# A change to a kernel

A Trainium2 kernel in Tile for eight cores. Each change is traced through the code before it is run; then its result is given, and at the end why.

## The inputs

From the reference program:

~~~python
D_MODEL = 1024
BATCH = 1
SEQ = 512
DEPTH = 1
D_MIX = D_MODEL
HEAD_DIM = 64
RWKV_HEADS = 6
D_RWKV = RWKV_HEADS * HEAD_DIM
DECAY_LORA = 64
AAA_LORA = 64
GATE_LORA = 128
RWKV_LNX_EPS = 64e-5
MOBA_HEADS = 6
D_MOBA = MOBA_HEADS * HEAD_DIM
MOBA_BLOCK = 256
MOBA_TOPK = 3
MOBA_QCHUNK = 32
GMLP_GROUPS = 4
D_GMLP = GMLP_GROUPS * HEAD_DIM
GMLP_CHUNK = 128
D_FF = ((8 * D_MODEL // 3 + 255) // 256) * 256
NORM_EPS = 1e-6
A_COLS = 3 * D_RWKV + DECAY_LORA + AAA_LORA + GATE_LORA
B_COLS = 3 * D_MOBA
C_COLS = 2 * D_GMLP
D_IN = A_COLS + B_COLS + C_COLS
kernel_name = "hymba_rwkv7_moba_gmlp_block"
_first_inputs = setup_float32
_narrow_inputs = setup_float32
~~~

The reference program's inputs, by name, type and shape, before any split over the cores:

~~~text
x: bfloat16 [1, 512, 1024]
pre_mix_g: bfloat16 [1, 1024]
w_in: bfloat16 [1, 1024, 3072]
rwkv_mu: bfloat16 [1, 1408]
rwkv_w0: bfloat16 [1, 384]
rwkv_w2: bfloat16 [1, 64, 384]
rwkv_a0: bfloat16 [1, 384]
rwkv_a2: bfloat16 [1, 64, 384]
rwkv_g2: bfloat16 [1, 128, 384]
rwkv_k_k: bfloat16 [1, 384]
rwkv_k_a: bfloat16 [1, 384]
rwkv_r_k: bfloat16 [1, 6, 64]
rwkv_lnx_g: bfloat16 [1, 384]
rwkv_lnx_b: bfloat16 [1, 384]
gmlp_ln_g: bfloat16 [1, 256]
gmlp_ln_b: bfloat16 [1, 256]
gmlp_w_s: bfloat16 [1, 4, 128, 128]
gmlp_b_s: bfloat16 [1, 4, 128]
w_out: bfloat16 [1, 1024, 1024]
post_mix_g: bfloat16 [1, 1024]
pre_ffn_g: bfloat16 [1, 1024]
w_ffn_in: bfloat16 [1, 1024, 5632]
w_ffn_out: bfloat16 [1, 2816, 1024]
post_ffn_g: bfloat16 [1, 1024]
~~~

## The kernel

This version passes the check below. Parts that the changes do not touch are left out, as marked.

~~~python
import math
from contextlib import ExitStack
import concourse.bass as bass
from concourse import mybir
BF = mybir.dt.bfloat16
F32 = mybir.dt.float32
AF = mybir.ActivationFunctionType
OP = mybir.AluOpType
AX = mybir.AxisListType
ALL = [list(range(8))]
def input_shard_spec():
    return {"w_ffn_out": (None, ("core_a", "core_b", "hbm"), None)}
def kernel(tc, ins, outs):
    nc = tc.nc
    V, S, P, T = nc.vector, nc.scalar, nc.gpsimd, nc.tensor
    with (
        ExitStack() as stack,
        tc.sbuf_pool(name="sb", bufs=1) as sb,
        tc.psum_pool(name="pa", bufs=3) as pa,
        tc.psum_pool(name="pb", bufs=2) as pb,
        tc.psum_pool(name="pd", bufs=1) as pd,
        tc.psum_pool(name="pc", bufs=2) as pc,
    ):
        def bank(pool, shape=None, dt=F32):
            return pool.tile(shape or [128, 512], dt, name="bank")
        def tl(name, shape, dt=BF, tag=None):
            return sb.tile(shape, dt, name=name, tag=tag or name)
# ... lines 28 to 36 left out
        ident = tl("ident", [128, 128])
        V.memset(ident[:], 1.0)
        P.affine_select(out=ident[:], in_=ident[:], pattern=[[-1, 128]], compare_op=OP.is_equal, fill=0.0, base=0, channel_multiplier=1)
        mhalf = tl("mhalf", [128, 4], F32)
        V.memset(mhalf[:], -0.5)
# ... lines 42 to 69 left out
        L = tl("L", [128, 4, 65], F32)
# ... lines 71 to 76 left out
        mu = ins["rwkv_mu"]
        def prow(eng, row, ap):
            n = ap.shape[0]
            eng.dma_start(
                out=prm[row : row + n, :].rearrange("p (a c) -> p a c", a=2),
                in_=ap.unsqueeze(1).broadcast_to([n, 2, 64]),
            )
# ... lines 84 to 95 left out
        def wcols(name, segs):
            width = sum(n for _, n in segs)
            t = tl(name, [128, 8, width])
            o = 0
            for start, n in segs:
                nc.sync.dma_start(
                    out=t[:, :, o : o + n],
                    in_=w_in[:, bass.ds(start, n)].rearrange("(k p) c -> p k c", p=128),
                )
                o += n
            return t
        w_k = wcols("w_k", [(384 + hd, 64)])
        w_r = wcols("w_r", [(0 + hd, 64)])
# ... lines 109 to 125 left out
        for o, start in enumerate([gm + 2560, gm + 2816, 2944 - gm]):
            nc.sync.dma_start(out=wg[:, :, 128 * o : 128 * o + 128], in_=w_in[:, bass.ds(start, 128)].rearrange("(k p) c -> p k c", p=128))
        def rsqrt(name, ss, scale, eps, n=1):
            t = tl(name, [128, n], F32)
            V.tensor_scalar(out=t[:], in0=ss, scalar1=scale, scalar2=eps, op0=OP.mult, op1=OP.add)
            r = tl(name + "r", [128, n], F32)
            P.tensor_tensor(out=r[:], in0=t[:], in1=mhalf[:, 0:n], op=OP.pow)
            return r
        gps = bank(pc, [128, 8], BF)
        T.transpose(gps[:], gcol[:], ident[0:8, 0:8])
        gpre = tl("gpre", [128, 8], F32)
        ssx = tl("ssx", [128, 4, 2], F32)
        sq = tl("sqs", [128, 1, 1024])
        rt = tl("rt", [128, 4], F32)
        ri = tl("ri", [128, 4], F32)
        hps = [[bank(pa), bank(pa), bank(pa), bank(pd)], None]
        def h_tile(i):
            if i == 2:
                hps[1] = [bank(pb), bank(pb), bank(pc), bank(pc)]
            dg = tl(f"dg{i}", [128, 128])
            V.tensor_scalar(out=dg[:], in0=ident[:], scalar1=ri[:, i : i + 1], scalar2=32.0, op0=OP.mult, op1=OP.mult)
            for k in range(8):
                o = 256 * (k % 2) + 128 * (i % 2)
                T.matmul(hps[i // 2][k // 2][:, o : o + 128], xs[i][:, 128 * k : 128 * k + 128], dg[:], start=True, stop=True)
        def h_evac(u):
            for j in range(4):
                src = hps[u][j][:].rearrange("p (k t) -> p k t", k=2)
                dst = hT[:, 2 * j : 2 * j + 2, 1 + 256 * u : 257 + 256 * u]
                if j % 2 == 0:
                    V.tensor_tensor(out=dst, in0=src, in1=gpre[:, 2 * j : 2 * j + 2].unsqueeze(2).broadcast_to([128, 2, 256]), op=OP.mult)
                else:
                    for k in range(2):
                        S.activation(out=dst[:, k], in_=src[:, k], func=AF.Copy, scale=gpre[:, 2 * j + k : 2 * j + k + 1])
        def square(i):
            S.activation(out=sq[:, 0, 0:400], in_=xs[i][:, 0:400], func=AF.Square, accum_out=ssx[:, i, 0:1])
            V.tensor_tensor_reduce(out=sq[:, 0, 400:1024], in0=xs[i][:, 400:1024], in1=xs[i][:, 400:1024], scale=1.0, scalar=0.0, op0=OP.mult, op1=OP.add, accum_out=ssx[:, i, 1:2])
        def rinv(i):
            V.tensor_scalar(out=rt[:, i : i + 1], in0=ssx[:, i, 0:1], scalar1=ssx[:, i, 1:2], scalar2=1024e-6, op0=OP.add, op1=OP.add)
            P.tensor_tensor(out=ri[:, i : i + 1], in0=rt[:, i : i + 1], in1=mhalf[:, 0:1], op=OP.pow)
# ... lines 165 to 167 left out
        mn8 = tl("mn8", [128, 64])
        i2 = tl("i2", [128, 64])
        with tc.manual_schedule(engines={mybir.EngineType.DVE, mybir.EngineType.Pool}):
            square(0)
# ... lines 172 to 184 left out
            h_evac(1)
            P.affine_select(out=tri[:, 0, :], in_=tri[:, 0, :], pattern=[[1, 128]], compare_op=OP.is_gt, fill=0.0, base=0, channel_multiplier=-1)
            P.affine_select(out=tri[:, 1, :], in_=tri[:, 1, :], pattern=[[1, 128]], compare_op=OP.is_ge, fill=0.0, base=0, channel_multiplier=-1)
            P.affine_select(out=low[:], in_=low[:], pattern=[[-1, 128]], compare_op=OP.is_gt, fill=0.0, base=0, channel_multiplier=1)
            b8v = blk8[:].rearrange("p (b j) -> p b j", j=8)
            P.affine_select(out=b8v, in_=b8v, pattern=[[-8, 16], [0, 8]], compare_op=OP.is_ge, fill=0.0, base=0, channel_multiplier=1)
            P.affine_select(out=b8v, in_=b8v, pattern=[[8, 16], [0, 8]], compare_op=OP.is_ge, fill=0.0, base=7, channel_multiplier=-1)
            P.affine_select(out=cbias[:], in_=cbias[:], pattern=[[-1, 128]], compare_op=OP.is_ge, fill=-1e30, base=0, channel_multiplier=1)
            for p in range(2):
                q = slice(64 * p, 64 * p + 64)
# ... lines 195 to 198 left out
                P.tensor_copy(out=m8[q, :], in_=blk8[q, q])
                P.tensor_copy(out=i2[q, :], in_=ident[q, q])
            P.tensor_scalar(out=mn8[:], in0=m8[:], scalar1=-1.0, scalar2=1.0, op0=OP.mult, op1=OP.add)
        gsel = tl("gsel", [128, 2], F32)
# ... lines 203 to 217 left out
        nc.sync.dma_start(out=wo[:, 6:8, :], in_=w_out[768:1024, :].rearrange("(r p) c -> p r c", p=128))
        xo = tl("xo", [128, 2, 256])
        for q in range(4):
            nc.sync.dma_start(
                out=xo[32 * q : 32 * q + 32, :, :],
                in_=x_in.rearrange("(a s) c -> s a c", a=2)[bass.ds(pid * 32, 32), :, 256 * q : 256 * q + 256],
            )
# ... lines 225 to 236 left out
        pps = bank(pc, [128, 32], BF)
        T.transpose(pps[:], prm[:], ident[0:32, 0:32])
        pcol = tl("pcol", [128, 32], F32)
        V.tensor_copy(out=pcol[:], in_=pps[:])
        V.memset(pcol[64:128, 2:3], 0.0)
        omu = tl("omu", [128, 6], F32)
        V.tensor_scalar(out=omu[:], in0=pcol[:, 0:6], scalar1=-1.0, scalar2=1.0, op0=OP.mult, op1=OP.add)
        half = tl("half", [128, 2], F32)
        V.tensor_scalar(out=half[:], in0=pcol[:, 6:8], scalar1=0.5, scalar2=None, op0=OP.mult)
        hka = tl("hka", [128, 2], F32)
        V.tensor_scalar(out=hka[:, 0:1], in0=pcol[:, 9:10], scalar1=0.5, scalar2=None, op0=OP.mult)
        V.tensor_scalar(out=hka[:, 1:2], in0=pcol[:, 9:10], scalar1=-0.5, scalar2=1.0, op0=OP.mult, op1=OP.add)
        k_k = pcol[:, 8:9]
        r_k = pcol[:, 10:11]
        def split_proj(w, cs, row):
            ps = bank(pa)
            for k in range(8):
                for e in range(2):
                    T.matmul(ps[64 * e : 64 * e + 64, 0:257], w[:, k, cs], hT[:, k, 256 * e : 256 * e + 257], start=(k == 0), stop=(k == 7))
            return ps
        def split_shift(ps, row):
            t = tl(f"sp{row}", [128, 256])
            S.activation(out=t[:], in_=ps[:, 1:257], func=AF.Copy, scale=omu[:, row : row + 1])
            o = tl(f"so{row}", [128, 256])
            V.scalar_tensor_tensor(out=o[:], in0=ps[:, 0:256], scalar=pcol[:, row : row + 1], in1=t[:], op0=OP.mult, op1=OP.add)
            return o
        def full_proj(pool, w, cs):
            ps = bank(pool)
            for k in range(8):
                T.matmul(ps[:], w[:, k, cs], hT[:, k, 1:513], start=(k == 0), stop=(k == 7))
            return ps
        def full_shift(ps, row):
            t = tl(f"fp{row}", [128, 512])
            S.activation(out=t[:], in_=ps[:], func=AF.Copy, scale=omu[:, row : row + 1])
            V.scalar_tensor_tensor(out=t[:, 1:512], in0=ps[:, 0:511], scalar=pcol[:, row : row + 1], in1=t[:, 1:512], op0=OP.mult, op1=OP.add)
            return t
        c64 = slice(0, 64)
        wps = split_proj(wl, c64, 3)
# ... lines 275 to 278 left out
        S.activation(out=thw[:], in_=wdx[:], func=AF.Tanh)
        kx = split_shift(kps, 1)
        sqk = tl("sqk", [128, 256])
        S.activation(out=sqk[:], in_=kx[:], func=AF.Square, scale=k_k)
        rps = split_proj(w_r, c64, 0)
        zps = bank(pc, [128, 256])
        for e in range(2):
            q = slice(64 * e, 64 * e + 64)
            T.matmul(zps[q, :], wa2[q, 0, :], thw[q, :], start=True, stop=True)
        adx = split_shift(adp, 4)
        nps = bank(pc, [128, 4])
        for f in range(2):
            T.matmul(nps[:, 2 * f : 2 * f + 2], sqk[:, 128 * f : 128 * f + 128], ones2[:], start=True, stop=True)
        nmx = tl("nmx", [128, 4], F32)
        V.tensor_scalar(out=nmx[:], in0=nps[:], scalar1=1e-24, scalar2=None, op0=OP.max)
        nri = tl("nri", [128, 4], F32)
        P.tensor_tensor(out=nri[:], in0=nmx[:], in1=mhalf[:], op=OP.pow)
        tz = tl("tz", [128, 256], F32)
        S.activation(out=tz[:], in_=zps[:], func=AF.Tanh, scale=0.5, bias=half[:, 0:1])
        hc = -0.5 * math.exp(-0.5)
        V.tensor_scalar(out=dz[:, :, 1:65], in0=tz[:].rearrange("p (c t) -> p c t", c=4), scalar1=hc, scalar2=hc, op0=OP.mult, op1=OP.add)
        V.tensor_tensor_scan(out=L[:].rearrange("p c t -> p (c t)"), data0=lmask[:].rearrange("p c t -> p (c t)"), data1=dz[:].rearrange("p c t -> p (c t)"), initial=0.0, op0=OP.mult, op1=OP.add)
# ... lines 301 to 303 left out
        for e in range(2):
            q = slice(64 * e, 64 * e + 64)
            T.matmul(aps[q, :], wa2[q, 1, :], adx[q, :], start=True, stop=True)
        ta = tl("ta", [128, 256])
        S.activation(out=ta[:], in_=aps[:], func=AF.Tanh, scale=0.5, bias=half[:, 1:2])
        eL = tl("eL", [128, 4, 65])
        S.activation(out=eL[:], in_=L[:], func=AF.Exp)
        emL = tl("emL", [128, 4, 64])
        S.activation(out=emL[:], in_=L[:, :, 1:65], func=AF.Exp, scale=-1.0)
        ndg = tl("ndg", [128, 4, 128])
        for c in range(4):
            V.tensor_scalar(out=ndg[:, c, :], in0=ident[:], scalar1=nri[:, c : c + 1], scalar2=None, op0=OP.mult)
        rb = bank(pc, [128, 256])
        for f in range(2):
# ... lines 318 to 321 left out
        V.tensor_scalar(out=f1[:], in0=ta[:], scalar1=hka[:, 0:1], scalar2=hka[:, 1:2], op0=OP.mult, op1=OP.add)
        kp = tl("kp", [128, 256])
        V.tensor_tensor(out=kp[:], in0=kx[:], in1=f1[:], op=OP.mult)
        ab = tl("ab", [128, 256])
        V.tensor_scalar(out=ab[:], in0=ta[:], scalar1=0.5, scalar2=0.5, op0=OP.mult, op1=OP.add)
        kkn = tl("kkn", [128, 256])
        V.scalar_tensor_tensor(out=kkn[:], in0=kx[:], scalar=k_k, in1=rb[:], op0=OP.mult, op1=OP.mult)
        bb = tl("bb", [128, 256])
        V.tensor_tensor(out=bb[:], in0=ab[:], in1=kkn[:], op=OP.mult)
        def v4(t):
            return t[:].rearrange("p (c t) -> p c t", c=4)
        XR = tl("XR", [128, 2, 2, 128])
        BT = tl("BT", [128, 2, 128])
        KT = tl("KT", [128, 2, 128])
        def q4(t):
            return t.rearrange("p h (q t) -> p h q t", q=2)
        def e4(t):
            return t.rearrange("p (h q) t -> p h q t", h=2)
        V.tensor_tensor(out=BT[:].rearrange("p h (q t) -> p (h q) t", q=2), in0=v4(bb), in1=emL[:], op=OP.mult)
        V.scalar_tensor_tensor(out=q4(XR[:, :, 0, :]), in0=e4(v4(kkn)), scalar=-1.0, in1=e4(eL[:, :, 0:64]), op0=OP.mult, op1=OP.mult)
        V.tensor_tensor(out=q4(XR[:, :, 1, :]), in0=e4(v4(rx)), in1=e4(eL[:, :, 1:65]), op=OP.mult)
# ... lines 343 to 350 left out
        def send(dst, src, **pat):
            sem = sems.pop()
            cc.remote_dma_broadcast_einops(dst, src, remote_sem=sem, **pat)
            cc.wait_inc(sem, 16, acquire=[dst])
        HP = [slice(0, 64), slice(64, 128)]
        GB = [tl(f"GB{e}", [128, 2, 2, 64]) for e in range(2)]
        GK = [tl(f"GK{e}", [128, 2, 2, 64]) for e in range(2)]
        A = [tl(f"A{e}", [128, 2, 64]) for e in range(2)]
        R = [tl(f"R{e}", [128, 2, 128]) for e in range(2)]
        bktok = tl("bktok", [128, 2, 4, 64])
        vtok = tl("vtok", [128, 4, 129])
        V.memset(vtok[:, :, 128:129], 1.0)
        V.tensor_tensor(out=KT[:].rearrange("p h (q t) -> p (h q) t", q=2), in0=v4(kp), in1=emL[:], op=OP.mult)
        pools = [pa, pb]
        def gram(dst, lt, e):
            ps = bank(pools[e], [128, 2, 2, 64])
            for h in range(2):
                for p in range(2):
                    T.matmul(ps[HP[p], h], lt[HP[e], h, HP[p]], XR[HP[e], h, :, HP[p]], start=True, stop=True)
            V.tensor_tensor(out=dst[e][:], in0=ps[:], in1=mgb[:], op=OP.mult)
        def gram_a(e):
            ps = bank(pools[e], [128, 2, 64])
            for h in range(2):
                for p in range(2):
                    T.matmul(ps[HP[p], h], XR[HP[e], h, 0, HP[p]], BT[HP[e], h, HP[p]], start=True, stop=True)
            V.tensor_tensor(out=A[e][:], in0=ps[:], in1=mlow[:], op=OP.mult)
        def shared_transposes():
            eLC = tl("eLC", [128, 4], F32)
            for e in range(2):
                for p in range(2):
                    S.activation(out=eLC[HP[1 - p], 2 * e : 2 * e + 2], in_=L[HP[e], p::2, 64], func=AF.Exp)
            vx = full_shift(vps, 2)
            vtp = bank(pc, [128, 512], BF)
            for c in range(4):
                T.transpose(vtp[:, 128 * c : 128 * c + 128], vx[:, 128 * c : 128 * c + 128], ident[:])
            S.activation(out=vtok[:, :, 0:128], in_=vtp[:].rearrange("p (c j) -> p c j", c=4), func=AF.Copy)
            tps = bank(pc, [128, 2, 3, 128], BF)
            for f in range(2):
                T.transpose(tps[:, f, 0, :], XR[:, f, 0, :], ident[:])
                T.transpose(tps[:, f, 1, :], BT[:, f, :], ident[:])
                T.transpose(tps[:, f, 2, :], KT[:, f, :], ident[:])
            for e in range(2):
                S.activation(out=R[e][:, :, 64:128], in_=tps[:, :, 0, 64 * e : 64 * e + 64], func=AF.Copy)
            for j in range(2):
                S.activation(
                    out=bktok[:, j].rearrange("p (e h) c -> p h e c", e=2),
                    in_=tps[:, :, 1 + j, :].rearrange("p h (e c) -> p h e c", e=2),
                    func=AF.Copy,
                )
            return eLC
        def keys():
            yield
            gram(GK, KT, 0)
            gram(GK, KT, 1)
            yield
            key_part(0)
            key_part(1)
        def key_part(e):
            r1p = bank(pools[e], [128, 2, 64])
            for h in range(2):
                for p in range(2):
                    T.matmul(r1p[HP[p], h], GK[e][HP[p], h, 0, :], vtok[HP[p], 2 * e + h, 0:64], start=True, stop=True)
            S.activation(out=R[e][:, :, 0:64], in_=r1p[:], func=AF.Copy)
        qk = tl("qk", [64, 2, 512])
        yx = tl("yx", [128, 4, 128])
        def qk_proj():
            S.activation(out=qk[:, 0, :], in_=qps[0:64, :], func=AF.Copy)
            S.activation(out=qk[:, 1, :], in_=qps[64:128, :], func=AF.Copy)
        def moba(a):
            mx = tl(f"mx{a}", [128, 2], F32)
            for j in range(2):
                i = 2 * a + j
                n = 128 * (i + 1)
                ps = bank(pc)
                T.matmul(ps[:, 0:n], qk[:, 0, 128 * i : n], qk[:, 1, 0:n], start=True, stop=False)
                T.matmul(ps[:, 128 * i : n], ident[:], cbias[:], start=False, stop=True)
                V.tensor_reduce(out=mx[:, j : j + 1], in_=ps[:, 0:n], axis=AX.X, op=OP.max)
            nmax = tl(f"nmax{a}", [128, 2])
            V.tensor_scalar(out=nmax[:], in0=mx[:], scalar1=-1.0, scalar2=None, op0=OP.mult)
            yield
            mt = bank(pc, [2, 128], BF)
            T.transpose(mt[:], nmax[:], ident[:])
            nrow = tl(f"nrow{a}", [2, 2, 128])
            V.tensor_tensor(out=nrow[:], in0=mt[:].unsqueeze(1).broadcast_to([2, 2, 128]), in1=ident[0:2, 0:2].unsqueeze(2).broadcast_to([2, 2, 128]), op=OP.mult)
            nflat = nrow[:].rearrange("p i t -> p (i t)")
            yield
            pts = {}
            for u in range(a + 1):
                ps = bank(pc)
                o = 0
                for b in (2 * u, 2 * u + 1):
                    q0 = max(256 * a, 128 * b)
                    n = 256 * a + 256 - q0
                    T.matmul(ps[:, o : o + n], qk[:, 1, 128 * b : 128 * b + 128], qk[:, 0, q0 : q0 + n], start=True, stop=False)
                    T.matmul(ps[:, o : o + n], ones4[0:2, :], nflat[:, q0 - 256 * a : 256], start=False, stop=(u < a))
                    if u == a:
                        T.matmul(ps[:, o : o + 128], cbias[:], ident[:], start=False, stop=True)
                    pts[b] = (u, o - (q0 - 256 * a))
                    o += n
                pt = tl(f"pt{a}{u}", [128, o])
                S.activation(out=pt[:], in_=ps[:, 0:o], func=AF.Exp, scale=0.125)
                for b in (2 * u, 2 * u + 1):
                    pts[b] = (pt, pts[b][1])
                yield
            mo = bank(pc, [128, 2, 65])
            for j in range(2):
                i = 2 * a + j
                for b in range(i + 1):
                    pt, o = pts[b]
                    T.matmul(mo[:, j, :], pt[:, o + 128 * j : o + 128 * j + 128], vtok[:, b, 64:129], start=(b == 0), stop=(b == i))
            rec = tl(f"rec{a}", [128, 2], F32)
            V.reciprocal(out=rec[:], in_=mo[:, :, 64])
            V.tensor_tensor(out=yx[:, 2 * a : 2 * a + 2, 64:128], in0=mo[:, :, 0:64], in1=rec[:].unsqueeze(2).broadcast_to([128, 2, 64]), op=OP.mult)
            yield
        P.affine_select(out=wsp[:], in_=wsp[:], pattern=[[0, 2], [-1, 128]], compare_op=OP.is_ge, fill=0.0, base=0, channel_multiplier=1)
        snd2 = tl("snd2", [128, 8, 32])
        def gmlp():
            wtp = bank(pd, [128, 2, 128], BF)
            for g in range(2):
                T.transpose(wtp[:, g, :], wsp[:, g, :], ident[:])
            wst = tl("wst", [128, 2, 128])
            S.activation(out=wst[:], in_=wtp[:], func=AF.Copy)
            yield
            gp = bank(pd)
# ... lines 475 to 483 left out
            ga = tl("ga", [128, 384], F32)
            S.activation(out=ga[:], in_=ps, func=AF.Square)
            V.tensor_scalar(out=ga[:], in0=ga[:], scalar1=0.044715, scalar2=1.0, op0=OP.mult, op1=OP.add)
            yield
            V.tensor_tensor(out=ga[:], in0=ps, in1=ga[:], op=OP.mult)
            S.activation(out=ga[:], in_=ga[:], func=AF.Tanh, scale=math.sqrt(2.0 / math.pi))
            yield
            go2 = tl("go2", [128, 384], F32)
# ... lines 492 to 503 left out
            for e in range(2):
                T.matmul(gp[HP[e], 384:512], gvn[:, HP[e]], wst[:, e, :], start=True, stop=True)
            spa = tl("spa", [128, 128], F32)
            V.tensor_tensor(out=spa[:], in0=gp[:, 384:512], in1=bsp[:], op=OP.add)
            for h in range(2):
                V.scalar_tensor_tensor(out=snd2[:, 4 * h : 4 * h + 4, :].rearrange("p r t -> p (r t)"), in0=spa[:], scalar=gsel[:, h : h + 1], in1=go2[:, 256:384], op0=OP.mult, op1=OP.mult)
            yield
        gate = tl("gate", [128, 4, 64])
        G1 = tl("G1", [128, 4, 64])
        G2 = tl("G2", [128, 4, 64])
        def gating():
            ps = bank(pd)
            for k in range(8):
                T.matmul(ps[:], wl[:, k, 128:256], hT[:, k, 1:513], start=(k == 0), stop=(k == 7))
                yield
            l2 = full_shift(ps, 5)
            tg = tl("tg", [128, 512])
            S.activation(out=tg[:], in_=l2[:], func=AF.Tanh, scale=0.5)
            V.tensor_scalar(out=tg[:], in0=tg[:], scalar1=0.5, scalar2=0.5, op0=OP.mult, op1=OP.add)
            gp = bank(pc, [128, 256])
            for c in range(4):
                T.matmul(gp[:, 64 * c : 64 * c + 64], tg[:, 128 * c : 128 * c + 128], g2[:], start=True, stop=True)
            S.activation(out=gate[:], in_=gp[:].rearrange("p (c i) -> p c i", c=4), func=AF.Copy)
            rkk = tl("rkk", [128, 256])
            V.scalar_tensor_tensor(out=rkk[:], in0=rx[:], scalar=r_k, in1=kp[:], op0=OP.mult, op1=OP.mult)
            bp = bank(pc, [128, 2, 2])
            for f in range(2):
                T.matmul(bp[:, f, :], rkk[:, 128 * f : 128 * f + 128], ones2[:], start=True, stop=True)
            bon = tl("bon", [128, 4])
            V.tensor_copy(out=bon[:].rearrange("p (e f) -> p f e", e=2), in_=bp[:])
            P.tensor_tensor(out=G1[:], in0=gate[:], in1=lng[:, 0, :].unsqueeze(1).broadcast_to([128, 4, 64]), op=OP.mult)
            P.tensor_tensor(out=G2[:], in0=vtok[:, :, 0:64], in1=bon[:].unsqueeze(2).broadcast_to([128, 4, 64]), op=OP.mult)
            P.tensor_tensor(out=G2[:], in0=G2[:], in1=lng[:, 1, :].unsqueeze(1).broadcast_to([128, 4, 64]), op=OP.add)
            P.tensor_tensor(out=G2[:], in0=G2[:], in1=gate[:], op=OP.mult)
        J32 = tl("J32", [128, 4, 32], F32)
        selq = tl("selq", [4, 4, 32])
        J = J32[:].rearrange("p q t -> p (q t)")
        gains = tl("gains", [128, 3, 256], F32)
        s3 = tl("s3", [128, 2], F32)
        scr = tl("scr", [128, 2, 256])
        x1 = [tl(f"x1{a}", [128, 256], F32) for a in range(2)]
        def tail_constants():
            j32 = tl("j32", [128, 32], F32)
            V.tensor_reduce(out=j32[:], in_=ident[:].rearrange("p (q t) -> p t q", q=4), axis=AX.X, op=OP.add)
            V.tensor_copy(out=J32[:], in_=j32[:].unsqueeze(1).broadcast_to([128, 4, 32]))
            V.tensor_copy(out=selq[:], in_=ident[0:4, 0:4].unsqueeze(2).broadcast_to([4, 4, 32]))
            for j0, j1 in ((0, 2), (2, 3)):
                yield
                ps = bank(pd)
                n = 256 * (j1 - j0)
                T.matmul(ps[:, 0:n], selq[:].rearrange("p q t -> p (q t)"), grow[:, j0:j1, :].rearrange("p j c -> p (j c)"), start=True, stop=True)
                V.tensor_copy(out=gains[:, j0:j1, :].rearrange("p j c -> p (j c)"), in_=ps[:, 0:n])
            yield
            for a in range(2):
                S.activation(out=scr[:, a, :], in_=xo[:, a, :], func=AF.Square, accum_out=s3[:, a : a + 1])
            yield
        def b2(m):
            return m[:].unsqueeze(1).broadcast_to([128, 2, 64])
        def prod(name, e, l, r, eng, add=None, mask=None, w=64):
            ps = bank(pools[e], [128, 2, w])
            pe_add = add is not None and eng is S
            for h in range(2):
                for p in range(2):
                    q = HP[p]
                    T.matmul(ps[q, h], l[q, h, :], r[q, h, :], start=True, stop=not pe_add)
                    if pe_add:
                        T.matmul(ps[q, h], ident[q, q], add[q, h, :], start=False, stop=True)
            t = tl(f"{name}{e}", [128, 2, w])
            if mask is not None:
                V.tensor_tensor(out=t[:], in0=ps[:], in1=b2(mask), op=OP.mult)
            elif eng is S:
                S.activation(out=t[:], in_=ps[:], func=AF.Copy)
            elif add is not None:
                V.tensor_tensor(out=t[:], in0=ps[:], in1=add[:], op=OP.add)
            else:
                V.tensor_copy(out=t[:], in_=ps[:])
            return t
        def solve_low(e):
            Ae = A[e][:]
            ATe = GB[e][:, :, 0, :]
            A8 = tl(f"A8{e}", [128, 2, 64])
            A8T = tl(f"A8T{e}", [128, 2, 64])
            V.tensor_tensor(out=A8[:], in0=Ae, in1=b2(m8), op=OP.mult)
            V.tensor_tensor(out=A8T[:], in0=ATe, in1=b2(m8), op=OP.mult)
            A2 = prod("A2", e, A8T, A8, S)
            A2T = prod("A2T", e, A8, A8T, V)
            IA8 = tl(f"IA8{e}", [128, 2, 64])
            IA8T = tl(f"IA8T{e}", [128, 2, 64])
            V.tensor_tensor(out=IA8T[:], in0=A8T[:], in1=b2(i2), op=OP.add)
            V.tensor_tensor(out=IA8[:], in0=A8[:], in1=b2(i2), op=OP.add)
            yield
            W = prod("W", e, IA8T, A2, S, add=IA8)
            A4T = prod("A4T", e, A2, A2T, V)
            WT = prod("WT", e, A2, IA8T, V, add=IA8T)
            yield
            return prod("DT", e, W, A4T, V, add=WT)
        def solve_high(e, DT):
            Ae = A[e][:]
            N1T = prod("N1T", e, Ae, DT, V, mask=mn8)
            v0 = prod("v0", e, DT, R[e], S, w=128)
            yield
            N1 = prod("N1", e, DT, Ae, V, mask=mn8)
            yield
            v1 = prod("v1", e, N1T, v0, S, add=v0, w=128)
            N2T = prod("N2T", e, N1, N1T, V)
            yield
            N2 = prod("N2", e, N1T, N1, S)
            v2 = prod("v2", e, N2T, v1, S, add=v1, w=128)
            yield
            N4T = prod("N4T", e, N2, N2T, V)
            yield
            return prod("UQ", e, N4T, v2, S, add=v2, w=128)
        st = [None]
        RQs = [None, None]
        def states(e):
            U = UQ[e]
            mn = bank(pools[e], [128, 2, 128])
            for h in range(2):
                tt = 2 * e + h
                for p in range(2):
                    q = HP[p]
                    o = mn[q, h, 64:128]
                    T.matmul(o, bktok[q, 0, tt, :], U[q, h, 0:64], start=True, stop=False)
                    T.matmul(o, bktok[q, 1, tt, :], vtok[q, tt, 0:64], start=False, stop=True)
                    o = mn[q, h, 0:64]
                    T.matmul(o, U[q, h, 64:128], bktok[q, 0, tt, :], start=True, stop=False)
                    T.matmul(o, ident[q, q], ident[q, q], start=False, stop=True)
            MN = tl(f"MN{e}", [128, 2, 128])
            V.tensor_copy(out=MN[:], in_=mn[:])
            rq = bank(pools[e], [128, 2, 64])
            for h in range(2):
                for p in range(2):
                    q = HP[p]
                    T.matmul(rq[q, h], U[q, h, 64:128], GB[e][q, h, 1, :], start=True, stop=False)
                    T.matmul(rq[q, h], ident[:, HP[e]], XR[:, h, 1, q], start=False, stop=True)
            RQ = tl(f"RQ{e}", [128, 2, 64])
            S.activation(out=RQ[:], in_=rq[:], func=AF.Copy)
            RQs[e] = RQ
            yield
            for h in range(2):
                for p in range(2):
                    c = 4 * e + 2 * h + p
                    if c == 7:
                        break
                    q, qn = HP[p], HP[1 - p]
                    ps = bank(pools[e], [128, 64])
                    T.matmul(ps[qn], ident[q, q], MN[q, h, 64:128], start=True, stop=(c == 0))
                    if c:
                        T.matmul(ps[qn], MN[q, h, 0:64], st[c][q], start=False, stop=True)
                    sn = tl(f"st{c + 1}", [128, 64])
                    V.tensor_scalar(out=sn[qn], in0=ps[qn], scalar1=eLC[qn, 2 * e + h : 2 * e + h + 1], scalar2=None, op0=OP.mult)
                    st.append(sn)
                    yield
        snd = [tl(f"snd{a}", [128, 8, 32]) for a in range(2)]
        def outputs(e):
            U, RQ = UQ[e], RQs[e]
            y = bank(pools[e], [128, 2, 64])
            for h in range(2):
                for p in range(2):
                    c, q, o = 4 * e + 2 * h + p, HP[p], y[HP[p], h]
                    T.matmul(o, GB[e][q, h, 1, :], U[q, h, 0:64], start=True, stop=False)
                    T.matmul(o, GK[e][q, h, 1, :], vtok[q, 2 * e + h, 0:64], start=False, stop=(c == 0))
                    if c:
                        T.matmul(o, RQ[q, h], st[c][q], start=False, stop=True)
            bst = tl(f"ybst{e}", [128, 2, 6], F32)
            mv = tl(f"ymv{e}", [128, 2, 2], F32)
            for h in range(2):
                V.bn_stats(out=bst[:, h], in_=y[:, h])
            for h in range(2):
                V.bn_aggr(out=mv[:, h], in_=bst[:, h])
            yr = rsqrt(f"yrs{e}", mv[:, :, 1], 1.0, 64e-5, 2)
            yield
            yc = tl(f"yc{e}", [128, 2, 64])
            for h in range(2):
                V.tensor_scalar(out=yc[:, h], in0=y[:, h], scalar1=mv[:, h, 0:1], scalar2=yr[:, h : h + 1], op0=OP.subtract, op1=OP.mult)
            V.tensor_tensor(out=yc[:], in0=yc[:], in1=G1[:, 2 * e : 2 * e + 2], op=OP.mult)
            V.tensor_tensor(out=yx[:, 2 * e : 2 * e + 2, 0:64], in0=yc[:], in1=G2[:, 2 * e : 2 * e + 2], op=OP.add)
            yield
        def exchange(e):
            yt = bank(pools[e], [128, 2, 128], BF)
            for h in range(2):
                T.transpose(yt[:, h], yx[:, 2 * e + h, :], ident[:])
            V.tensor_copy(out=snd[e][:].rearrange("p r t -> p (r t)"), in_=yt[:].rearrange("p h t -> p (h t)"))
            send(rcv[e][:], snd[e][:], rearrange="R p S f -> S p R f")
        def post(a):
            mix = bank(pools[a], [128, 256])
            slots = [(rcv[a][:, k, :], k) for k in range(6)] + [(gmr[:, 4 * a + j, :], 6 + j % 2) for j in range(4)]
            for j, (lhs, k) in enumerate(slots):
                for q in range(4):
                    T.matmul(mix[32 * q : 32 * q + 32, :], lhs, wo[:, k, 256 * q : 256 * q + 256], start=(j == 0), stop=(j == 9), tile_position=(0, 32 * q))
            yield
            sa = tl(f"sa{a}", [128, 4], F32)
            mg = tl(f"mg{a}", [128, 256], F32)
            V.tensor_tensor(out=mg[:], in0=mix[:], in1=gains[:, 0, :], op=OP.mult)
            S.activation(out=scr[:, a, :], in_=mix[:], func=AF.Square, accum_out=sa[:, 0:1])
            sc2 = tl(f"sc2{a}", [128, 256])
            V.tensor_tensor_reduce(out=sc2[:], in0=mg[:], in1=xo[:, a, :], scale=2.0, scalar=0.0, op0=OP.mult, op1=OP.add, accum_out=sa[:, 1:2])
            S.activation(out=scr[:, a, :], in_=mg[:], func=AF.Square, accum_out=sa[:, 2:3])
            V.tensor_copy(out=sa[:, 3:4], in_=s3[:, a : a + 1])
            yield
            ps = bank(pools[a], [128, 4])
            T.matmul(ps[:], J, sa[:], start=True, stop=True)
            ss = tl(f"ss{a}", [128, 4], F32)
            V.tensor_copy(out=ss[:], in_=ps[:])
            rm = rsqrt(f"rm{a}", ss[:, 0:1], 1.0 / 1024, 1e-6)
            yield
            t1 = tl(f"t1{a}", [128, 1], F32)
            V.scalar_tensor_tensor(out=t1[:], in0=ss[:, 2:3], scalar=rm[:], in1=ss[:, 1:2], op0=OP.mult, op1=OP.add)
            t2 = tl(f"t2{a}", [128, 1], F32)
            V.scalar_tensor_tensor(out=t2[:], in0=t1[:], scalar=rm[:], in1=ss[:, 3:4], op0=OP.mult, op1=OP.add)
            r2 = rsqrt(f"r2{a}", t2[:], 1.0 / 1024, 1e-6)
            yield
            h2 = tl(f"h2{a}", [128, 256])
            V.scalar_tensor_tensor(out=x1[a][:], in0=mg[:], scalar=rm[:], in1=xo[:, a, :], op0=OP.mult, op1=OP.add)
            V.tensor_tensor(out=h2[:], in0=x1[a][:], in1=gains[:, 1, :], op=OP.mult)
            yield
            dg2 = tl(f"dg2{a}", [128, 128])
            V.tensor_scalar(out=dg2[:], in0=ident[:], scalar1=r2[:], scalar2=None, op0=OP.mult)
            hp2 = bank(pools[a], [128, 2, 4, 32])
            for b in range(2):
                T.matmul(hp2[:, b].rearrange("p q t -> p (q t)"), h2[:, 128 * b : 128 * b + 128], dg2[:], start=True, stop=True)
            hsn = tl(f"hsn{a}", [128, 2, 128])
            for b in range(2):
                src = hp2[:, b].rearrange("p q t -> p (q t)")
                if b:
                    V.tensor_copy(out=hsn[:, b], in_=src)
                else:
                    S.activation(out=hsn[:, b], in_=src, func=AF.Copy)
                send(hall[a][:, b], hsn[:, b], repeat="R p c -> S p R c")
            yield
        ov = outs[0][0].rearrange("(a r t) c -> a t r c", r=8, a=2)
        acts = [None, None]
        obs = [None, None]
        def ffn_in(a):
            act = acts[a] = tl(f"act{a}", [128, 3, 256])
            for m in range(3):
                n = 128 if m < 2 else 96
                ps = bank(pa, [128, 2, 256])
                for e in range(2):
                    for j in range(8):
                        b, q = j // 4, j % 4
                        T.matmul(ps[0:n, e, :], wf[:, 2 * q + b, e, 128 * m : 128 * m + n], hall[a][:, b, :, 32 * q : 32 * q + 32], start=(j == 0), stop=(j == 7))
                    if e == 0:
                        yield
                sg = tl(f"sg{a}{m}", [128, 256])
                S.activation(out=sg[0:n], in_=ps[0:n, 0, :], func=AF.Silu)
                V.tensor_tensor(out=act[0:n, m, :], in0=sg[0:n], in1=ps[0:n, 1, :], op=OP.mult)
                yield
        def ffn_out(a):
            act = acts[a]
            fs = tl(f"fs{a}", [128, 8, 256])
            banks = [bank(pool, [128, 2, 256]) for pool in (pc, pc, pa, pa)]
            for s, ms in ((0, (0, 1)), (0, (2,)), (1, (0, 1, 2))):
                for s2, ps in enumerate(banks):
                    tok = 32 * (2 * s2 + s)
                    for m in ms:
                        n = 128 if m < 2 else 96
                        for q in range(4):
                            T.matmul(ps[32 * q : 32 * q + 32, s, :], act[0:n, m, tok : tok + 32], wd[0:n, m, 256 * q : 256 * q + 256], start=(m == 0), stop=(m == 2), tile_position=(0, 32 * q))
                    if s:
                        if s2 % 2:
                            V.tensor_copy(out=fs[:, 2 * s2 : 2 * s2 + 2, :], in_=ps[:])
                        else:
                            S.activation(out=fs[:, 2 * s2 : 2 * s2 + 2, :], in_=ps[:], func=AF.Copy)
            send(fr[a][:], fs[:], rearrange="R p S f -> S p R f")
        def final(a):
            fp = bank(pb, [128, 256])
            for r in range(8):
                T.matmul(fp[:], ident[:], fr[a][:, r, :], start=(r == 0), stop=(r == 7))
            sf = tl(f"sf{a}", [128, 1], F32)
            S.activation(out=scr[:, a, :], in_=fp[:], func=AF.Square, accum_out=sf[:])
            fg = tl(f"fg{a}", [128, 256], F32)
            V.tensor_tensor(out=fg[:], in0=fp[:], in1=gains[:, 2, :], op=OP.mult)
            yield
            ps = bank(pb, [128, 1])
            T.matmul(ps[:], J, sf[:], start=True, stop=True)
            rf = rsqrt(f"rf{a}", ps[:], 1.0 / 1024, 1e-6)
            ob = tl(f"ob{a}", [128, 256])
            V.scalar_tensor_tensor(out=ob[:], in0=fg[:], scalar=rf[:], in1=x1[a][:], op0=OP.mult, op1=OP.add)
            obs[a] = ob
            yield
        def gather(a):
            send(oall[a][:], obs[a][:], repeat="R p c -> S p R c")
            for q in range(4):
                eng = nc.scalar if a and q % 2 else nc.sync
                eng.dma_start(out=ov[a, :, :, 256 * q : 256 * q + 256], in_=oall[a][32 * q : 32 * q + 32, :, :])
        def together(*gens):
            live, done = list(enumerate(gens)), {}
            while live:
                for k, g in list(live):
                    try:
                        next(g)
                    except StopIteration as r:
                        done[k] = r.value
                        live.remove((k, g))
            return [done[k] for k in range(len(gens))]
        for e in range(2):
            gram_a(e)
            gram(GB, BT, e)
        def go(order):
            for name in order.replace(" ", ""):
                next(G[name], None)
        gd = gating()
        G = dict(x=moba(0), m=gmlp(), c=tail_constants())
        def some(name, n):
            for _ in range(n):
                yield next(G[name], None)
        def fill():
            yield from gd
            yield from some("x", 2)
            yield from some("m", 7)
            yield from some("c", 1)
        eLC = shared_transposes()
        DT = together(solve_low(0), solve_low(1), keys())
        qk_proj()
        UQ = together(solve_high(0, DT[0]), solve_high(1, DT[1]), fill())
        E = mybir.EngineType
        stack.enter_context(tc.manual_schedule(engines={E.PE, E.Activation, E.DVE, E.Pool}))
        G.update(s=states(0), t=states(1), o=outputs(0), p=outputs(1), y=moba(1), u=post(0), v=post(1), f=ffn_in(0), g=ffn_in(1), j=final(0), k=final(1))
        go("s m s m s s s o x m t x o")
        exchange(0)
        go("m t y m")
        send(gmr[:], snd2[:], rearrange="R p S f -> S p R f")
        go("t y c c t u y p c u p u y u u u y")
        exchange(1)
        go("v f v f v f v v f v f v f")
        ffn_out(0)
        go("g g g g j g g j")
        ffn_out(1)
        gather(0)
        go("k k")
        gather(1)
~~~

## The check

Each version is built for the chip and then run in the instruction-level simulator with its race detector on. The run must end, and the outputs must be finite and agree with the reference within bounds. A version can fail by a data race, a semaphore race, a deadlock, NaN or inf, wrong values, a read of memory that it has not written, or a refusal by the build. The simulator fills memory that was never written with NaN and refuses most reads of bytes that still belong to an earlier tile. Tile gives a tile its slot at its first write; tiles of one tag take their slots in the order in which the code first writes them, while other ready work may be reordered; a deadlock over slots is found when the kernel is built.

## Change 1, to the kernel above

~~~diff
--- before.py
+++ after.py
@@ -547,6 +547,8 @@
             V.tensor_reduce(out=j32[:], in_=ident[:].rearrange("p (q t) -> p t q", q=4), axis=AX.X, op=OP.add)
             V.tensor_copy(out=J32[:], in_=j32[:].unsqueeze(1).broadcast_to([128, 4, 32]))
             V.tensor_copy(out=selq[:], in_=ident[0:4, 0:4].unsqueeze(2).broadcast_to([4, 4, 32]))
+            for a in range(2):
+                S.activation(out=scr[:, a, :], in_=xo[:, a, :], func=AF.Square, accum_out=s3[:, a : a + 1])
             for j0, j1 in ((0, 2), (2, 3)):
                 yield
                 ps = bank(pd)
@@ -554,12 +556,9 @@
                 T.matmul(ps[:, 0:n], selq[:].rearrange("p q t -> p (q t)"), grow[:, j0:j1, :].rearrange("p j c -> p (j c)"), start=True, stop=True)
                 V.tensor_copy(out=gains[:, j0:j1, :].rearrange("p j c -> p (j c)"), in_=ps[:, 0:n])
             yield
-            for a in range(2):
-                S.activation(out=scr[:, a, :], in_=xo[:, a, :], func=AF.Square, accum_out=s3[:, a : a + 1])
-            yield
         def b2(m):
             return m[:].unsqueeze(1).broadcast_to([128, 2, 64])
-        def prod(name, e, l, r, eng, add=None, mask=None, w=64):
+        def prod(name, e, l, r, eng, add=None, mask=None, w=64, one=False):
             ps = bank(pools[e], [128, 2, w])
             pe_add = add is not None and eng is S
             for h in range(2):
@@ -569,7 +568,9 @@
                     if pe_add:
                         T.matmul(ps[q, h], ident[q, q], add[q, h, :], start=False, stop=True)
             t = tl(f"{name}{e}", [128, 2, w])
-            if mask is not None:
+            if one:
+                V.tensor_tensor(out=t[:], in0=ps[:], in1=b2(i2), op=OP.add)
+            elif mask is not None:
                 V.tensor_tensor(out=t[:], in0=ps[:], in1=b2(mask), op=OP.mult)
             elif eng is S:
                 S.activation(out=t[:], in_=ps[:], func=AF.Copy)
@@ -577,6 +578,10 @@
                 V.tensor_tensor(out=t[:], in0=ps[:], in1=add[:], op=OP.add)
             else:
                 V.tensor_copy(out=t[:], in_=ps[:])
+            return t
+        def plus_one(name, e, m):
+            t = tl(f"{name}{e}", [128, 2, 64])
+            P.tensor_tensor(out=t[:], in0=m[:], in1=b2(i2), op=OP.add)
             return t
         def solve_low(e):
             Ae = A[e][:]
@@ -603,16 +608,19 @@
             v0 = prod("v0", e, DT, R[e], S, w=128)
             yield
             N1 = prod("N1", e, DT, Ae, V, mask=mn8)
-            yield
-            v1 = prod("v1", e, N1T, v0, S, add=v0, w=128)
+            I1T = plus_one("I1T", e, N1T)
+            yield
             N2T = prod("N2T", e, N1, N1T, V)
-            yield
+            v1 = prod("v1", e, I1T, v0, S, w=128)
+            yield
+            I2T = plus_one("I2T", e, N2T)
             N2 = prod("N2", e, N1T, N1, S)
-            v2 = prod("v2", e, N2T, v1, S, add=v1, w=128)
-            yield
-            N4T = prod("N4T", e, N2, N2T, V)
-            yield
-            return prod("UQ", e, N4T, v2, S, add=v2, w=128)
+            yield
+            I4T = prod("I4T", e, N2, N2T, V, one=True)
+            v2 = prod("v2", e, I2T, v1, S, w=128)
+            yield
+            UQ_[e] = prod("UQ", e, I4T, v2, S, w=128)
+        UQ_ = [None, None]
         st = [None]
         RQs = [None, None]
         def states(e):
@@ -622,14 +630,16 @@
                 tt = 2 * e + h
                 for p in range(2):
                     q = HP[p]
-                    o = mn[q, h, 64:128]
+                    o = mn[HP[1 - p], h, 64:128]
                     T.matmul(o, bktok[q, 0, tt, :], U[q, h, 0:64], start=True, stop=False)
                     T.matmul(o, bktok[q, 1, tt, :], vtok[q, tt, 0:64], start=False, stop=True)
                     o = mn[q, h, 0:64]
-                    T.matmul(o, U[q, h, 64:128], bktok[q, 0, tt, :], start=True, stop=False)
-                    T.matmul(o, ident[q, q], ident[q, q], start=False, stop=True)
-            MN = tl(f"MN{e}", [128, 2, 128])
-            V.tensor_copy(out=MN[:], in_=mn[:])
+                    T.matmul(o, U[q, h, 64:128], bktok[q, 0, tt, :], start=True, stop=True)
+            M = tl(f"M{e}", [128, 2, 64])
+            V.tensor_tensor(out=M[:], in0=mn[:, :, 0:64], in1=b2(i2), op=OP.add)
+            D = tl(f"D{e}", [128, 2, 64], F32)
+            for h in range(2):
+                S.activation(out=D[:, h], in_=mn[:, h, 64:128], func=AF.Copy, scale=eLC[:, 2 * e + h : 2 * e + h + 1])
             rq = bank(pools[e], [128, 2, 64])
             for h in range(2):
                 for p in range(2):
@@ -646,12 +656,13 @@
                     if c == 7:
                         break
                     q, qn = HP[p], HP[1 - p]
-                    ps = bank(pools[e], [128, 64])
-                    T.matmul(ps[qn], ident[q, q], MN[q, h, 64:128], start=True, stop=(c == 0))
-                    if c:
-                        T.matmul(ps[qn], MN[q, h, 0:64], st[c][q], start=False, stop=True)
                     sn = tl(f"st{c + 1}", [128, 64])
-                    V.tensor_scalar(out=sn[qn], in0=ps[qn], scalar1=eLC[qn, 2 * e + h : 2 * e + h + 1], scalar2=None, op0=OP.mult)
+                    if c == 0:
+                        V.tensor_copy(out=sn[qn], in_=D[qn, h])
+                    else:
+                        ps = bank(pools[e], [128, 64])
+                        T.matmul(ps[qn], M[q, h], st[c][q], start=True, stop=True)
+                        V.scalar_tensor_tensor(out=sn[qn], in0=ps[qn], scalar=eLC[qn, 2 * e + h : 2 * e + h + 1], in1=D[qn, h], op0=OP.mult, op1=OP.add)
                     st.append(sn)
                     yield
         snd = [tl(f"snd{a}", [128, 8, 32]) for a in range(2)]
@@ -811,20 +822,21 @@
         def fill():
             yield from gd
             yield from some("x", 2)
-            yield from some("m", 7)
+            yield from some("m", 5)
             yield from some("c", 1)
         eLC = shared_transposes()
         DT = together(solve_low(0), solve_low(1), keys())
         qk_proj()
-        UQ = together(solve_high(0, DT[0]), solve_high(1, DT[1]), fill())
+        together(solve_high(0, DT[0]), solve_high(1, DT[1]), fill())
+        UQ = UQ_
         E = mybir.EngineType
         stack.enter_context(tc.manual_schedule(engines={E.PE, E.Activation, E.DVE, E.Pool}))
         G.update(s=states(0), t=states(1), o=outputs(0), p=outputs(1), y=moba(1), u=post(0), v=post(1), f=ffn_in(0), g=ffn_in(1), j=final(0), k=final(1))
-        go("s m s m s s s o x m t x o")
+        go("s s m s m s o m s x m m o t x")
         exchange(0)
         go("m t y m")
         send(gmr[:], snd2[:], rearrange="R p S f -> S p R f")
-        go("t y c c t u y p c u p u y u u u y")
+        go("t y c c t u y u u p y u u u p y")
         exchange(1)
         go("v f v f v f v v f v f v f")
         ffn_out(0)
~~~

### Trace

1. Hunks in diff order.
- `tail_constants`: the two Square activations into `scr`/`s3` move before the first yield, and the last yield goes.
- `prod` gains `one`, which adds `b2(i2)` on VectorE. `plus_one` adds `i2` on GpSimd.
- `solve_high`: tiles `I1T`, `I2T`, `I4T` replace the `add=` forms, and the result goes into `UQ_[e]`.
- `states`: the second half of `mn` now lands on `HP[1 - p]`. `MN` becomes `M` (bf16) and `D` (F32).
- Chain: one matmul per chunk, none for c=0.
- `fill` steps `m` 5 times instead of 7; two `go` strings are reordered.

2. Does `s3` have its data early enough? `xo` is filled by four DMAs, each covering 32 partitions, placed before the solves. The first `c` step runs in `fill`. The reader is `V.tensor_copy(out=sa[:, 3:4], in_=s3[:, a : a + 1])` in the second `u`. The three remaining yields of `c` are met by one step in `fill` and two in `c c`, so the loops (0,2) and (2,3) both finish and all of `gains` is written before the second `u`. No fourth `c` step is needed.

3. Is the algebra of `solve_high` kept? A product is `l.T @ r`. Before: `N1T.T v0 + v0`. Now `I1T = N1T + I`, so `I1T.T v0` gives the same. `i2` holds an identity in each half, from `P.tensor_copy(out=i2[q, :], in_=ident[q, q])`. `I2T` follows the same form. `I4T` reads `ps` from PSUM and `i2` from SBUF, one PSUM input on VectorE. `plus_one` on GpSimd reads only SBUF tiles. N1, N2 and N4 lie below the blocked diagonal, so bf16 rounding of the sum leaves their entries as they were.

4. Are the new names bound in time? `UQ_ = [None, None]` runs when the kernel body reaches it, before any generator steps. `together` drains both solvers, so both entries are set. `UQ = UQ_` precedes the first step of `states`. `eLC` is assigned by `shared_transposes()` earlier. That holds.

5. Step counts by hand.
- `s`: five steps, as before. At the first `o`, four have run, so `st` is [None, st1, st2, st3]; `outputs(0)` reads indices 1 to 3. The fifth adds st4, and the second `t` (c=4) reads it.
- `t`: four steps, ending with st7, before the first `p`.
- `m`: 5 + 5 + 2 = 12, against 7 + 3 + 2 = 12.
- `x`: 2 + 2; its last precedes `exchange(0)`.
- `y`: five, `u`: six, `p`: two, all as before, and `exchange(1)` follows the last `p` and `y`.

gmlp is partly left out, so its bank use between those steps cannot be followed in full.

6. Do slots stall? In `pa` (three) `y` of `outputs(0)` is held from the first `o` to the second; between them step five of `s` takes one bank. `mn` and `rq` have been read by then. In `pb` (two) `y` of `outputs(1)` is held while the `u` steps use `pa`. `pd` (one) is taken by `c c` only after the last `m`. In the printed lines no step needs a third bank of `pb`.

7. Chain arithmetic. `D[:, h]` is `mn[:, h, 64:128]` times `eLC[:, 2e+h]`. `eLC` was written on `HP[1 - p]` for p=0 and 1, so all 128 partitions of it exist, and `mn` covers both halves. For c=1 (h=0, p=1): q=64..127, qn=0..63; `M[q, 0]` against `st[1][q]`, and st1 was written on 64..127. The output on 0..63 is `ps*eLC + D`, equal to the old `(ps + mn)*eLC`. For c=0 the copy from `D[64:128, 0]` gives st1. For c=6, q=0..63 and st6 was written by c=5 on 0..63. Values agree. `scalar_tensor_tensor` has one PSUM input, and its SBUF operands start on the same quadrant.

8. Are the accumulate bits of `mn` safe? Each two-matmul group into `o` finishes before another `start=True` is issued in that bank. The Trainium skill's PSUM page says a first matmul clears bits, not data, so finished columns survive. No partial sum is lost this way.

9. Which row tile writes which quadrant of `mn`? All of `mn[128, 2, 128]` in F32 is 1024 bytes, one bank. The row tile follows the operands' partitions q, the column tile the output's partitions. Issue order for e=0:
- h=0, p=0: `bktok[0:64]` with `U[0:64]`, then `vtok[0:64]`, into partitions 64..127; then `U[0:64]` into 0..63.
- h=0, p=1: operands on 64..127 into partitions 0..63, two matmuls; then 64..127 into 64..127.
- h=1, p=0: operands on 0..63 into 64..127 again.

Before the change, row tile 0 wrote only 0..63 and row tile 64 only 64..127. Now the last matmul of p=0 and the first of p=1 come from different row tiles and write quadrants 0 and 1 of one bank, next to each other in the queue. The same happens in quadrants 2 and 3 at the turn from h=0 to h=1.

10. Does anything order that pair? The columns are disjoint (0:64 and 64:128), but the Trainium skill's PSUM page makes the collision one of bank and quadrant, not address: two TensorE writes from different row tiles of one tiling mode there raise `PSUM_COLLISION`, at four or more columns. Here there are 64. The TensorE page says matmuls in distinct row groups run concurrently, with starts a few nanoseconds apart; that they end in order does not keep their writes apart. Tile gives two TensorE instructions queue order only, which is enough except across row tiles. No semaphore stands between them: all operands are ready from the solves, and both halves share one tile `mn`. No full-row matmul intervenes; the removed `ident[q, q]` matmul was a half-row one too.

11. Do other matmuls show the same pattern? `rq` mixes a 64-row matmul with a 128-row one, whose rows overlap those of the first. The chain's `ps[qn]` crosses halves too, but each chunk has its own bank and one row tile. `gram` keeps one row tile per bank. Only `mn` alternates disjoint row tiles in one quadrant, for both e=0 and e=1.

12. Weighing. Names, counts, chain values and visible slots close. The remaining fault is step 9: adjacent, unordered PSUM writes from two row tiles into one bank and quadrant, met at the first `s` on any schedule, because TensorE is kept in code order there. The values would come out right if the check let that overlap by, and that is the doubt left. The forecast is a refusal as a PSUM bank conflict in `states`.

Verdict before the run: it fails with a data race (chance of passing: 37 in 100).

### Result

The version failed with a data race.

~~~text
concourse.bass_interp.WorkerRaceCondition: Worker process crashed during simulation: 1 (exit code 1), 2 (exit code 1), 3 (exit code 1), 4 (exit code 1), 5 (exit code 1), 6 (exit code 1), 7 (exit code 1), 8 (exit code 1)
Worker 1 raised bass_rust.PsumBankConflict: PSUM bank conflict (core 0): PE WRITE(bank_933) and the earlier PE WRITE(bank_933) both use PSUM bank 1, partitions 0-31, and nothing orders them: the earlier instruction is PE instruction #652 and engine PE is only synchronized with PE instructions through #624. PSUM collision: two Tensor Engine matmuls from different row tiles (stationary operands at SBUF partitions 0 and 64, tiling mode 64x64) write the same PSUM bank quadrant (partitions 0-63 and 0-63) without ordering. The PE array runs different row tiles of one tiling mode concurrently; on trn [cut]
Prior Instruction I-936 :  PE Matmult out=[dt.float32@bank_933_set:[[256, 64], [1, 64]]] in=[dt.bfloat16@bktok_527_set:[[512, 64], [1, 64]], dt.bfloat16@UQ0_861_set+64:[[256, 64], [1, 64]]] start_tensor_calc=True stop_tensor_calc=True tile_size=(64, 64) tile_position=(0, 0) ldweights=False  layer=timed_kernel
Current Instruction I-937 :  PE Matmult out=[dt.float32@bank_933_set+64:[[256, 64], [1, 64]]] in=[dt.bfloat16@UQ0_861_set+16384:[[256, 64], [1, 64]], dt.bfloat16@bktok_527_set+32768:[[512, 64], [1, 64]]] start_tensor_calc=True stop_tensor_calc=False tile_size=(64, 64) tile_position=(64, 0) ldweights=False  layer=timed_kernel
Prior Instruction Traceback:
File "kernel.py", line 835, in kernel
go("s s m s m s o m s x m m o t x")
File "kernel.py", line 816, in go
next(G[name], None)
File "kernel.py", line 637, in states
T.matmul(o, U[q, h, 64:128], bktok[q, 0, tt, :], start=True, stop=True)
~~~

## Trying a fix

Steps 9 and 10 found it: I-936 (#652, row tile 0, columns 0:64) and I-937 (row tile 64, offset +64) both write partitions 0-63 of `bank_933`, which is `mn`; PE is synchronized only through #624. Each half of `mn` needs its own bank, for both `e`.

~~~diff
--- before.py
+++ after.py
@@ -626,19 +626,20 @@
         def states(e):
             U = UQ[e]
-            mn = bank(pools[e], [128, 2, 128])
+            mn = bank(pools[e], [128, 2, 64])
+            dn = bank(pools[e], [128, 2, 64])
             for h in range(2):
                 tt = 2 * e + h
                 for p in range(2):
                     q = HP[p]
-                    o = mn[HP[1 - p], h, 64:128]
+                    o = dn[HP[1 - p], h]
                     T.matmul(o, bktok[q, 0, tt, :], U[q, h, 0:64], start=True, stop=False)
                     T.matmul(o, bktok[q, 1, tt, :], vtok[q, tt, 0:64], start=False, stop=True)
-                    o = mn[q, h, 0:64]
+                    o = mn[q, h]
                     T.matmul(o, U[q, h, 64:128], bktok[q, 0, tt, :], start=True, stop=True)
             M = tl(f"M{e}", [128, 2, 64])
-            V.tensor_tensor(out=M[:], in0=mn[:, :, 0:64], in1=b2(i2), op=OP.add)
+            V.tensor_tensor(out=M[:], in0=mn[:], in1=b2(i2), op=OP.add)
             D = tl(f"D{e}", [128, 2, 64], F32)
             for h in range(2):
-                S.activation(out=D[:, h], in_=mn[:, h, 64:128], func=AF.Copy, scale=eLC[:, 2 * e + h : 2 * e + h + 1])
+                S.activation(out=D[:, h], in_=dn[:, h], func=AF.Copy, scale=eLC[:, 2 * e + h : 2 * e + h + 1])
             rq = bank(pools[e], [128, 2, 64])
             for h in range(2):
~~~

In `mn` row tile `q` now writes only partitions `q`, and in `dn` only the other half, so no quadrant sees two row tiles. The new risk is slots: `pb` has two, both taken by `mn` and `dn` in `states(1)`, so `rq` waits for a reader. `M` and `D` are evacuated before `rq` in code order and need nothing from it, so no deadlock follows. A later fault could still be hidden in the reordered tail. Chance of passing: 88 in 100.

The patched version passed the check.

The pass bears out the cause and the bank count in the forecast. The patch cures the fault: `M` and `D` are still formed as the change wanted, and no order was added between the two row tiles. It costs one more bank per `states`; in `pb`, `rq` now has to wait until one of `mn` and `dn` has been read. No other printed place needs mending. The patched version was not run on a chip.

## Why change 1 failed

The deciding rule stands in the Trainium skill's PSUM page and in the message: matmuls from different row tiles of one tiling mode may not write one bank and quadrant unordered, disjoint columns or not. Before the change both halves went to `mn[q, ...]`, so row tile and quadrant went together. A chip would meet the fault too: that page gives error 1004 as measured for such writes at four or more fp32 columns per matmul, and here there are 64.

The trace in hindsight. The trace's forecast was right, for the real cause. Steps 9 and 10 decided it and hold: step 9 lists operand and output partitions in issue order, and step 10 supplies the rule and the missing wait.

The result settles the doubt in step 12, whether the check would let the overlap by. The message does not reach the turn from h=0 to h=1, which step 9 also names; the patched version removes that one too.

The counts in step 5 stand when recounted: `m` 5+5+2 against 7+3+2, `s` five, `t` four, `y` five, `u` six. So does that of step 2, `c` one plus two. Step 5 noted that gmlp is partly left out; the fault did not rest on it.

To carry over. When a change moves a half-row matmul's output to other partitions, list row tile and output quadrant for every matmul into that bank; two row tiles of one tiling mode in one bank and quadrant need ordering beyond the queue, even at disjoint columns.
